# A change to a kernel

A Trainium2 kernel in raw Bass. Each change is traced through the code before it is run; then its result is given, and at the end why.

## The inputs

From the reference program:

~~~python
D_MODEL = 1024
BATCH = 1
SEQ = 1024
DEPTH = 1
N_MIXERS = 2
N_HGRN = (DEPTH + N_MIXERS - 1) // N_MIXERS
N_CONV = DEPTH // N_MIXERS
HGRN_EXPAND = 128
HGRN_HEADS = D_MODEL // HGRN_EXPAND
HGRN_DK = HGRN_EXPAND
HGRN_FDIM = HGRN_HEADS * HGRN_DK
HGRN_DV = D_MODEL // HGRN_HEADS
HGRN_CHUNK = 64
CONV_WIDTH = 31
FFN_CONV_WIDTH = 3
D_FF = 2816
N_MOD = 6
EPS = 1e-6
kernel_name = "hybrid_hgrn2_conformer_convffn_adaln"
_drawn_inputs = setup_inputs
def setup_inputs(seed: int = 0) -> dict:
    key = jax.random.key(seed)
    ks = jax.random.split(key, 24)
    D, F = D_MODEL, D_FF
    nrm = lambda k, shape, s: jax.random.normal(k, shape, jnp.float32) * s
    return {
        "x": nrm(ks[0], (BATCH, SEQ, D), 1.0),
        "c": nrm(ks[1], (BATCH, D), 1.0),
        "ada_w": nrm(ks[2], (DEPTH, D, N_MOD * D), 0.5 * D ** -0.5),
        "ada_b": nrm(ks[3], (DEPTH, N_MOD * D), 0.02),
        "pre_mix_g": 1.0 + nrm(ks[4], (DEPTH, D), 0.02),
        "post_mix_g": 1.0 + nrm(ks[5], (DEPTH, D), 0.02),
        "pre_ffn_g": 1.0 + nrm(ks[6], (DEPTH, D), 0.02),
        "post_ffn_g": 1.0 + nrm(ks[7], (DEPTH, D), 0.02),
        "hgrn_w_in": nrm(ks[8], (N_HGRN, D, 2 * HGRN_FDIM + 2 * D), D ** -0.5),
        "hgrn_lb_logits": nrm(ks[9], (DEPTH + 1, HGRN_FDIM), 1.0),
        "hgrn_gnorm_g": 1.0 + nrm(ks[10], (N_HGRN, HGRN_DV), 0.02),
        "hgrn_w_out": nrm(ks[11], (N_HGRN, D, D), D ** -0.5),
        "conv_w_in": nrm(ks[12], (N_CONV, D, 2 * D), D ** -0.5),
        "conv_b_in": nrm(ks[13], (N_CONV, 2 * D), 0.02),
        "conv_dw_w": nrm(ks[14], (N_CONV, CONV_WIDTH, D), CONV_WIDTH ** -0.5),
        "conv_dw_b": nrm(ks[15], (N_CONV, D), 0.02),
        "conv_ln_g": 1.0 + nrm(ks[16], (N_CONV, D), 0.02),
        "conv_ln_b": nrm(ks[17], (N_CONV, D), 0.02),
        "conv_w_out": nrm(ks[18], (N_CONV, D, D), D ** -0.5),
        "conv_b_out": nrm(ks[19], (N_CONV, D), 0.02),
        "ffn_w_up": nrm(ks[20], (DEPTH, D, 2 * F), D ** -0.5),
        "ffn_dw_w": nrm(ks[21], (DEPTH, FFN_CONV_WIDTH, 2 * F), FFN_CONV_WIDTH ** -0.5),
        "ffn_dw_b": nrm(ks[22], (DEPTH, 2 * F), 0.02),
        "ffn_w_down": nrm(ks[23], (DEPTH, F, D), F ** -0.5),
    }
def setup_inputs(seed=0):
    import zlib
    import numpy as np
    out = dict(_drawn_inputs(seed))
    spreads = {}
    factors = {'pre_mix_g': 7.453,
     'post_mix_g': 8.0,
     'pre_ffn_g': 20.739,
     'post_ffn_g': 34.09,
     'hgrn_gnorm_g': 8.0,
     'ffn_dw_b': 21.505}
    for name, (base, spread) in spreads.items():
        noise = np.random.default_rng([zlib.crc32(name.encode()), seed]).standard_normal(out[name].shape)
        drawn = base * np.exp(spread * noise) if base else spread * noise
        out[name] = __import__('jax').numpy.asarray(drawn.astype(out[name].dtype))
    for name, factor in factors.items():
        out[name] = (out[name] * factor).astype(out[name].dtype)
    return out
~~~

## The kernel

This version passes the check below. Parts that the changes do not touch are left out, as marked.

~~~python
from contextlib import ExitStack
import concourse.bass as bass
from concourse import mybir
ALU = mybir.AluOpType
ACT = mybir.ActivationFunctionType
F32 = mybir.dt.float32
F32R = mybir.dt.float32r
I32 = mybir.dt.int32
AX_X = mybir.AxisListType.X
P = 128
EPS = 1e-6
BANK = 512
class Tally:
    def __init__(self):
        self.base, self.n = 0, 0
# ... lines 16 to 22 left out
        self.base, self.n = base, 0
def hybrid_layer(nc, x, c, ada_w, ada_b, pre_mix_g, post_mix_g, pre_ffn_g, post_ffn_g,
                 w_in, lb_logits, gnorm_g, w_out, w_up, dw_w, dw_b, w_down, out):
    T, D = x.shape[1], x.shape[2]
    NT = T // P
    KD = D // P
    H = KD
    F = w_down.shape[1]
    FT = F // P
    TH = T // BANK
    LEVELS = 7
    AC = BANK
    JH = KD // 2
    START_PIECES = 2 * D // AC
    PIECES = 6 * D // AC
# ... lines 38 to 40 left out
    ada_cols = ada_w.rearrange("l (j p) n -> p (l j) n", p=P)
    w_in_cols = w_in.rearrange("l (k p) n -> p (l k) n", p=P)
    w_out_rows = w_out.rearrange("l (k p) n -> (l k) p n", p=P)
    w_up_cols = w_up.rearrange("l (k p) n -> p (l k) n", p=P)
    w_down_rows = w_down.rearrange("l (k p) n -> (l k) p n", p=P)
# ... lines 46 to 48 left out
    with ctx:
        def sb(name, shape, dt=F32, where=None):
            return (where or ctx).enter_context(nc.sbuf_tensor(name, shape, dt))
        def sem(name):
            return ctx.enter_context(nc.semaphore(name))
# ... lines 54 to 56 left out
        minus_half = sb("minus_half", [P, 8])
        VR = 5 * KD + 1
        vec_cols = sb("vec_cols", [P, VR])
# ... lines 60 to 62 left out
        ffn_scale = sb("ffn_scale", [P, KD])
        ffn_shift = sb("ffn_shift", [P, KD])
        low = sb("low", [P, H])
        high = sb("high", [P, H])
        cond = sb("cond", [P, KD])
        tiny = sb("tiny", [P, 8, 8])
        stat = sb("stat", [P, 8, 8])
        mod_rows = sb("mod_rows", [P, 4, D])
        mod_flat = mod_rows[:, :, :].rearrange("p v d -> p (v d)")
        early = ExitStack()
        hT = sb("hT", [P, 2, KD, T], F32R, early)
# ... lines 74 to 95 stand in the diff
        h_f32 = [q_dec, k_dec]
# ... lines 97 to 105 stand in the diff
        up_split = sb("up_split", [P, 2, 2, KD, P], F32R, up)
        up_raw = sb("up_raw", [P, 2, KD, P], F32, up)
        act = sb("act", [P, FT, T], F32, up)
        conv_a, conv_b, sig_a = mod_rows[:, 0, :], mod_rows[:, 1, :], mod_rows[:, 2, :]
        up.close()
        early.close()
# ... lines 112 to 118 stand in the diff
        down.close()
        ps = ctx.enter_context(nc.psum_tensor("ps", [P, 8, BANK], F32))
        def pair(n):
            return ps[:, 2 * n:2 * n + 2, :].rearrange("p a b -> p (a b)")
        vec_in = sem("vec_in")
# ... lines 124 to 136 stand in the diff
        consts_made = sem("consts_made")
# ... lines 138 to 152 left out
        ada_used = sem("ada_used")
        ada_summed = sem("ada_summed")
        ada_spread = sem("ada_spread")
        ada_rowed = sem("ada_rowed")
        mod_turned = sem("mod_turned")
        mods_made = sem("mods_made")
        w_hi = sem("w_hi")
        w_lo = sem("w_lo")
        projected = sem("projected")
        sig_done = sem("sig_done")
        sig_used = sem("sig_used")
# ... lines 164 to 177 left out
        o_turned = sem("o_turned")
        head_out = sem("head_out")
        wo_hi = sem("wo_hi")
        wo_lo = sem("wo_lo")
        o_hi = [sem(f"o_hi{q}") for q in range(2)]
        o_lo = [sem(f"o_lo{q}") for q in range(2)]
        o_used = [sem(f"o_used{q}") for q in range(2)]
# ... lines 185 to 197 left out
        conved = [sem(f"conved{s}") for s in range(2)]
# ... lines 199 to 201 left out
        a_lo = sem("a_lo")
        wd_hi = sem("wd_hi")
        wd_lo = sem("wd_lo")
        downed = sem("downed")
        y_bank = sem("y_bank")
        out_squared = sem("out_squared")
        left_kept = sem("left_kept")
        out_mean = sem("out_mean")
        out_rooted = sem("out_rooted")
# ... lines 211 to 213 left out
        def _(sp):
# ... lines 215 to 222 left out
            def load_w(n, col):
# ... lines 224 to 268 stand in the diff
            with sp.Fori(0, NT // 2 - 1) as ii:
                for u in range(2):
                    sp.wait_ge(x1_made, 2 * ii + u + 1)
                    sp.dma_start(x1_rows[2 * ii + u], mod_rows[:, 1 + u, :]).then_inc(x1_stored[u], 16)
                    sp.dma_start(slabs[:, 1 + u, :], x_rows[2 * ii + u + 2]).then_inc(xt_in[u], 16)
# ... lines 274 to 276 left out
            for u in range(2):
                sp.wait_ge(x1_made, NT - 1 + u)
                sp.dma_start(x1_rows[NT - 2 + u], mod_rows[:, 1 + u, :]).then_inc(x1_stored[u], 16)
            with sp.Fori(0, FT - 1) as j:
                for s in range(2):
                    sp.wait_ge(up_lo[s], j + 1)
# ... lines 283 to 304 stand in the diff
                if t + 2 < NT:
# ... lines 306 to 309 left out
        def _(pool):
# ... lines 311 to 333 left out
            with pool.Fori(0, H) as h:
                pool.wait_ge(o_mean, h + 1)
                pool.tensor_tensor(stat[:, 1, :], tiny[:, 1, :], minus_half[:, :], ALU.pow).then_inc(rooted, 1)
            with pool.Fori(0, NT) as i:
                pool.wait_ge(y_mean, i + 1)
                pool.tensor_tensor(stat[:, 2, 0:1], tiny[:, 2, 0:1], minus_half[:, 0:1],
                                   ALU.pow).then_inc(rooted, 1)
# ... lines 341 to 349 stand in the diff
            for i in range(NT):
# ... lines 351 to 357 stand in the diff
            sa.activation(cond[:, :], vec_cols[:, 0:KD], ACT.Sigmoid).then_inc(c_sig, 1)
            def split_w(n, s, load):
                sa.wait_ge(w_in_arrived[s], 16 * load)
                if not isinstance(n, int) or n >= 2:
                    sa.wait_ge(projected, n - 1)
                sa.activation(w_split[:, s, 0, :, :], w_raw[:, s, :, :], ACT.Copy).then_inc(w_hi, 1)
# ... lines 364 to 372 stand in the diff
                sa.wait_ge(x_turned, k + 1)
                if k >= 2:
                    sa.wait_ge(h_split, k - 1)
                sa.activation(h_f32[k % 2][:, :], pair(k % 2), ACT.Identity, bias=mix_shift[:, k:k + 1],
                              scale=mix_scale[:, k:k + 1]).then_inc(h_scaled, 1)
# ... lines 378 to 404 left out
            with sa.Fori(0, H - 1) as h:
# ... lines 406 to 409 left out
                split_w(4 * h + 5, 1, 2 * h + 3)
                head_keys(h)
                ada_row(START_PIECES + h, h)
# ... lines 413 to 433 stand in the diff
                sa.activation(o_split[:, q, 0, :, :],
                              oT[:, q * (KD // 2):(q + 1) * (KD // 2), bass.ts(i, P)],
                              ACT.Copy).then_inc(o_hi[q], 1)
# ... lines 437 to 445 left out
            def norm_x1(i, u):
                sa.wait_ge(x1_made, i + 1)
                sa.activation(pair(3), mod_rows[:, 1 + u, :], ACT.Square,
                              accum_out=tiny[:, 7, 0:1]).then_inc(x1_squared, 1)
                if not isinstance(i, int) or i > 0:
                    sa.wait_ge(h2_split, i)
                sa.wait_ge(rooted, 1 + H + 2 * i + 2)
# ... lines 453 to 460 stand in the diff
            norm_x1(0, 0)
            def mixer_tile(i, u):
                split_o(i + 1, 0)
# ... lines 464 to 501 left out
            with sa.Fori(1, FT - 1) as j:
# ... lines 503 to 505 left out
                first_tap(j, 1, conv_b)
# ... lines 507 to 518 stand in the diff
                              accum_out=tiny[:, half, t:t + 1]).then_inc(out_squared, 1)
            sa.wait_ge(upped[1], FT)
            sa.wait_ge(gated, 2)
# ... lines 522 to 540 stand in the diff
                square_out(1, t)
        @block.vector
        def _(ve):
            own = Tally()
            def link(ins):
                ins.then_inc(dve_own, own.up())
                ve.wait_ge(dve_own, own.now)
# ... lines 548 to 570 left out
            def split_w(n, s):
                ve.wait_ge(w_hi, n + 1)
                ve.tensor_tensor(w_split[:, s, 1, :, :], w_raw[:, s, :, :], w_split[:, s, 0, :, :].bitcast(F32),
                                 ALU.subtract).then_inc(w_lo, 1)
# ... lines 575 to 586 stand in the diff
                                                          in1=acc, op0=ALU.mult, op1=ALU.add)
                        if j == JH - 1:
                            ins.then_inc(ada_used, 1)
                            ve.wait_ge(ada_used, 2 * p + s + 1)
# ... lines 591 to 605 stand in the diff
            for k in range(KD):
                ve.wait_ge(h_scaled, k + 1)
                link(ve.tensor_copy(hT[:, 0, k, :], h_f32[k % 2][:, :]))
# ... lines 609 to 649 left out
            def head_start(h):
                ve.wait_ge(sig_used, 3 * h + 1)
                ve.tensor_scalar(k_dec[:, :], f_dec[:, :], -1.0, 1.0, ALU.mult, ALU.add)
                ve.wait_ge(sig_done, 3 * h + 2)
                ve.tensor_tensor(q_act[:, :], pair(1), gate[:, :], ALU.mult).then_inc(sig_used, 1)
                ve.wait_ge(sig_used, 3 * h + 2)
                ve.tensor_tensor(q_dec[:, :], q_act[:, :], f_dec[:, :], ALU.mult).then_inc(decayed, 1)
                split_w(4 * h + 3, 1)
                for n in (1, 2):
                    take_level(h, n)
            def gate_out(h):
                ve.wait_ge(sig_done, 3 * h + 3)
                ve.tensor_tensor(g_act[:, :], pair(1), gate[:, :], ALU.mult).then_inc(sig_used, 1)
            def head_states(h):
                tot = total(LEVELS)
                kv = pair(2).rearrange("p (c d) -> p c d", d=P)
                ve.wait_ge(chunk_kv, h + 1)
                link(ve.tensor_copy(states[:, 0, :], kv[:, 0, :]))
                for ch in range(1, NT - 1):
                    ins = ve.scalar_tensor_tensor(out=states[:, ch, :], in0=states[:, ch - 1, :],
                                                  scalar=tot[:, ch:ch + 1], in1=kv[:, ch, :],
                                                  op0=ALU.mult, op1=ALU.add)
                    if ch < NT - 2:
                        link(ins)
                ins.then_inc(states_ready, 1)
            def head_norm(h):
                o = pair(3).rearrange("p (c d) -> p c d", d=P)
                ve.wait_ge(o_squared, h + 1)
                link(ve.reduce_sum(tiny[:, 2, :], tok[:, :, :], axis=AX_X))
                ve.tensor_scalar(tiny[:, 1, :], tiny[:, 2, :], 1.0 / P, EPS, ALU.mult, ALU.add).then_inc(o_mean, 1)
                ve.wait_ge(rooted, h + 2)
                ve.tensor_tensor(tok[:, :, :], o, stat[:, 1, :].unsqueeze(2).broadcast_to((P, NT, P)),
                                 ALU.mult).then_inc(o_normed, 1)
            def head_end(h):
                ve.wait_ge(o_turned, h + 1)
                ve.wait_ge(sig_used, 3 * h + 3)
                ve.scalar_tensor_tensor(out=oT[:, h, :], in0=pair(2), scalar=vec_cols[:, 5 * KD:VR],
                                        in1=g_act[:, :], op0=ALU.mult, op1=ALU.mult).then_inc(head_out, 1)
# ... lines 688 to 692 left out
            with ve.Fori(0, H - 1) as h:
# ... lines 694 to 704 left out
                head_end(h)
                ve.wait_ge(ada_summed, START_PIECES + h + 1)
                ada_piece(START_PIECES + h + 1)
# ... lines 708 to 733 stand in the diff
                                 oT[:, q * (KD // 2):(q + 1) * (KD // 2), bass.ts(i, P)],
                                 o_split[:, q, 0, :, :].bitcast(F32), ALU.subtract).then_inc(o_lo[q], 1)
            def make_x1(i, u, times):
                x1 = mod_rows[:, 1 + u, :]
                ve.wait_ge(y_squared, i + 1)
                ve.tensor_scalar(tiny[:, 2, 0:1], tiny[:, 6, 0:1], 1.0 / D, EPS,
                                 ALU.mult, ALU.add).then_inc(y_mean, 1)
                if not isinstance(times, int) or times > 0:
# ... lines 742 to 747 left out
            def mean_x1(i):
                ve.wait_ge(x1_squared, i + 1)
                ve.tensor_scalar(tiny[:, 3, 0:1], tiny[:, 7, 0:1], 1.0 / D, EPS,
                                 ALU.mult, ALU.add).then_inc(x1_mean, 1)
            def split_h2(i):
                h2 = norm_tile.rearrange("p (k t) -> p k t", t=P)
                hi, lo = hT[:, 0, :, bass.ts(i, P)], hT[:, 1, :, bass.ts(i, P)]
                ve.wait_ge(h2_scaled, i + 1)
# ... lines 756 to 762 stand in the diff
            mean_x1(0)
            def mixer_tile(i, u, times):
                split_o(i + 1, 0)
# ... lines 766 to 770 left out
            base, per = own.now, 4
# ... lines 772 to 802 left out
            base, per = own.now, 3
            with ve.Fori(0, FT - 1) as j:
# ... lines 805 to 809 left out
                gate_ffn(j)
# ... lines 811 to 854 stand in the diff
            PARTS = ((HI, HI), (HI, LO), (LO, HI))
            def turn(dst, src, n=P):
                return pe.transpose(dst, src, ident[0:n, 0:n])
            pe.wait_ge(consts_made, 3 + LEVELS + 1)
# ... lines 859 to 861 left out
            for t in range(4):
                last = turn(ps[:, 5, 2 * FT * t:2 * FT * (t + 1)], dw_rows[:, t, :], 2 * FT)
            last.then_inc(dw_turned, 1)
            def spread(p):
                pe.wait_ge(ada_summed, p + 1)
                if not isinstance(p, int) or p > 0:
                    pe.wait_ge(ada_rowed, p)
                pe.matmul(ps[:, 6, :], ones[:, :], ada_acc[:, :], start=True, stop=True).then_inc(ada_spread, 1)
# ... lines 870 to 876 stand in the diff
                spread(p)
            pe.wait_ge(ada_rowed, START_PIECES)
# ... lines 879 to 881 left out
            for k in range(KD):
                if k >= 2:
                    pe.wait_ge(h_scaled, k - 1)
                for i in range(NT):
                    last = turn(pair(k % 2)[:, i * P:(i + 1) * P], x_sb[:, i, k * P:(k + 1) * P])
                last.then_inc(x_turned, 1)
            def project_quarter(s, half, kh, done=None):
                for k in range(kh * (KD // 2), (kh + 1) * (KD // 2)):
                    for n, (a, b) in enumerate(PARTS):
                        last = pe.matmul(ps[:, 2 * s + half, :], w_split[:, s, a, k, :],
# ... lines 892 to 946 left out
            def turn_outputs(h):
                pe.wait_ge(o_normed, h + 1)
                for ch in range(NT):
                    last = turn(chunk(pair(2), ch), tok[:, ch, :])
                last.then_inc(o_turned, 1)
# ... lines 952 to 997 left out
            last_head = H - 1
            head_first_half(last_head)
# ... lines 1000 to 1038 stand in the diff
                    for n, (a, b) in enumerate(PARTS):
                        last = pe.matmul(ps[:, 2 * s + half, :], up_split[:, s, a, k, :],
# ... lines 1041 to 1055 left out
            with pe.Fori(1, FT) as j:
                for s in range(2):
                    pe.wait_ge(up_lo[s], j + 1)
# ... lines 1059 to 1088 stand in the diff
        "hgrn_lb_logits", "hgrn_gnorm_g", "hgrn_w_out", "ffn_w_up", "ffn_dw_w", "ffn_dw_b", "ffn_w_down"]
def kernel(**inputs):
# ... lines 1091 to 1105 left out
~~~

## The check

Each version is built for the chip and then run in the instruction-level simulator with its race detector on. The run must end, and the outputs must be finite and agree with the reference within bounds. A version can fail by a data race, a semaphore race, a deadlock, NaN or inf, wrong values, a read of memory that it has not written, or a refusal by the build. The simulator fills memory that was never written with NaN and refuses most reads of bytes that still belong to an earlier tile.

## Change 1, to the kernel above

~~~diff
--- before.py
+++ after.py
@@ -74,22 +74,29 @@
         mixer = ExitStack()
         oT = sb("oT", [P, H, T], F32, mixer)
         head = ExitStack()
-        w_split = sb("w_split", [P, 2, 2, KD, P], F32R, head)
         w_raw = sb("w_raw", [P, 2, KD, P], F32, head)
         ada_raw = sb("ada_raw", [P, 2, JH, AC], F32, head)
-        f_dec = sb("f_dec", [P, T], F32, head)
-        q_act = sb("q_act", [P, T], F32, head)
-        gate = sb("gate", [P, T], F32, head)
-        ada_acc = sb("ada_acc", [P, AC], F32, head)
-        ada_bias = sb("ada_bias", [1, AC], F32, head)
-        k_dec = sb("k_dec", [P, T], F32, head)
-        q_dec = sb("q_dec", [P, T], F32, head)
-        v_tok = sb("v_tok", [P, NT, P], F32, head)
-        tok = sb("tok", [P, NT, P], F32, head)
-        scores = sb("scores", [P, T], F32, head)
-        g_act = sb("g_act", [P, T], F32, head)
-        totals = sb("totals", [P, T], F32, head)
-        states = sb("states", [P, NT - 1, P], F32, head)
+        w_split = sb("w_split", [P, 2, 2, KD, P], F32R, head)
+        late = ExitStack()
+        f_dec = sb("f_dec", [P, T], F32, late)
+        q_act = sb("q_act", [P, T], F32, late)
+        gate = sb("gate", [P, T], F32, late)
+        k_dec = sb("k_dec", [P, T], F32, late)
+        totals = sb("totals", [P, T], F32, late)
+        v_tok = sb("v_tok", [P, NT, P], F32, late)
+        scores = sb("scores", [P, T], F32, late)
+        q_dec = sb("q_dec", [P, T], F32, late)
+        tok = sb("tok", [P, NT, P], F32, late)
+        g_act = sb("g_act", [P, T], F32, late)
+        states = sb("states", [P, NT - 1, P], F32, late)
+        ada_acc = sb("ada_acc", [P, AC], F32, late)
+        ada_bias = sb("ada_bias", [1, AC], F32, late)
+        late.close()
+        start = ExitStack()
+        ada_more = sb("ada_more", [P, 3, JH, AC], F32, start)
+        start.close()
+        ada_slot = [ada_raw[:, 0], ada_raw[:, 1], ada_more[:, 0], ada_more[:, 1], ada_more[:, 2]]
+        start_bias = mod_flat[0:1, 2 * D:4 * D]
         x_sb = oT
         vec_rows = tok[0:VR, 0, :]
         dw_rows = g_act[0:2 * FT, 0:4 * P].rearrange("n (t p) -> n t p", t=4)
@@ -97,9 +104,13 @@
         head.close()
         project = ExitStack()
         slabs = sb("slabs", [P, 3, D], F32, project)
-        wo_split = sb("wo_split", [P, KD, 2, D], F32R, project)
+        WO_EARLY = 5
+        wo_early = sb("wo_early", [P, WO_EARLY, 2, D], F32R, project)
         o_split = sb("o_split", [P, 2, 2, KD // 2, P], F32R, project)
+        wo_late = sb("wo_late", [P, KD - WO_EARLY, 2, D], F32R, project)
         norm_tile = slabs[:, 0, :]
+        def wo_split(k, part):
+            return wo_early[:, k, part, :] if k < WO_EARLY else wo_late[:, k - WO_EARLY, part, :]
         project.close()
         mixer.close()
         up = ExitStack()
@@ -112,7 +123,7 @@
         down = ExitStack()
         a_split = sb("a_split", [P, 2, 2, T], F32R, down)
         wd_split = sb("wd_split", [P, 2, 2, BANK], F32R, down)
-        wd_raw = sb("wd_raw", [P, 2, BANK], F32, down)
+        wd_raw = sb("wd_raw", [P, 4, BANK], F32, down)
         y_left = sb("y_left", [P, NT, BANK], F32, down)
         x1_in = sb("x1_in", [P, 2, D], F32, down)
         out_sb = sb("out_sb", [P, 2, D], F32, down)
@@ -124,13 +135,15 @@
         dw_in = sem("dw_in")
         x_in = [sem(f"x_in{i}") for i in range(NT)]
         w_in_arrived = [sem(f"w_in_arrived{s}") for s in range(2)]
+        start_in = [sem(f"start_in{m}") for m in range(2 * START_PIECES)]
+        start_bias_in = sem("start_bias_in")
         ada_in = [sem(f"ada_in{s}") for s in range(2)]
         post_in = sem("post_in")
-        wo_in = [sem(f"wo_in{s}") for s in range(3)]
+        wo_in = [sem(f"wo_in{s}") for s in range(2)]
         xt_in = [sem(f"xt_in{u}") for u in range(2)]
         x1_stored = [sem(f"x1_stored{u}") for u in range(2)]
         up_in = [sem(f"up_in{s}") for s in range(2)]
-        wd_in = [sem(f"wd_in{s}") for s in range(2)]
+        wd_in = [sem(f"wd_in{s}") for s in range(4)]
         x1_back = [sem(f"x1_back{u}") for u in range(2)]
         out_stored = [sem(f"out_stored{u}") for u in range(2)]
         pool_own = sem("pool_own")
@@ -224,45 +237,49 @@
                 sp.dma_start(w_raw[:, n % 2, :, :], w_in_cols[:, :, col]).then_inc(w_in_arrived[n % 2], 16)
             def load_piece(p, k):
                 for s in range(2):
-                    if not isinstance(k, int) or k > 0:
-                        sp.wait_ge(ada_used, 2 * k - 1 + s)
+                    sp.wait_ge(ada_used, 2 * p - 1 + s)
                     sp.dma_start(ada_raw[:, s, :, :],
                                  ada_cols[:, s * JH:(s + 1) * JH, bass.ts(p, AC)]).then_inc(ada_in[s], 16)
                     if s == 1:
-                        if not isinstance(k, int) or k > 0:
-                            sp.wait_ge(ada_summed, k)
+                        sp.wait_ge(ada_summed, p)
                         sp.dma_start(ada_bias[:, :], ada_b[:, bass.ts(p, AC)]).then_inc(ada_in[1], 16)
             for i in range(NT):
                 sp.dma_start(x_sb[:, i, :], x_rows[i]).then_inc(x_in[i], 16)
+            sp.dma_start(start_bias, ada_b[:, 0:2 * D]).then_inc(start_bias_in, 16)
+            for m in range(2 * START_PIECES):
+                if m >= len(ada_slot):
+                    sp.wait_ge(ada_used, m - len(ada_slot) + 1)
+                sp.dma_start(ada_slot[m % len(ada_slot)],
+                             ada_cols[:, m % 2 * JH:(m % 2 + 1) * JH, m // 2 * AC:(m // 2 + 1) * AC]
+                             ).then_inc(start_in[m], 16)
             load_w(0, slice(F_COL, F_COL + P))
             load_w(1, slice(Q_COL, Q_COL + P))
-            for p in range(START_PIECES):
-                load_piece(p, p)
             sp.wait_ge(w_lo, 1)
             load_w(2, slice(I_COL, I_COL + P))
             sp.wait_ge(w_lo, 2)
             load_w(3, slice(G_COL, G_COL + P))
-            load_piece(START_PIECES, START_PIECES)
+            load_piece(START_PIECES, 0)
             with sp.Fori(0, H - 1) as h:
                 sp.wait_ge(w_lo, 4 * h + 3)
                 load_w(0, bass.ds(F_COL + P + h * P, P))
                 sp.wait_ge(w_lo, 4 * h + 4)
                 load_w(1, bass.ds(Q_COL + P + h * P, P))
-                load_piece(h + START_PIECES + 1, h + START_PIECES + 1)
+                load_piece(h + START_PIECES + 1, h + 1)
                 sp.wait_ge(w_lo, 4 * h + 5)
                 load_w(0, bass.ds(I_COL + P + h * P, P))
                 sp.wait_ge(w_lo, 4 * h + 6)
                 load_w(1, bass.ds(G_COL + P + h * P, P))
-            sp.wait_ge(projected, 4 * H)
-            sp.dma_start(slabs[:, 0, :], post_mix_g.broadcast_to((P, D))).then_inc(post_in, 16)
-            sp.dma_start(slabs[:, 1, :], post_ffn_g.broadcast_to((P, D))).then_inc(post_in, 16)
+            sp.wait_ge(w_lo, 4 * H)
+            sp.wait_ge(ada_summed, PIECES)
             for k in range(KD):
-                s = (k + 2) % 3
-                if k in (1, 2):
-                    sp.wait_ge(mods_made, 2 + k)
-                if k >= 3:
-                    sp.wait_ge(wo_lo, k - 2)
-                sp.dma_start(slabs[:, s, :], w_out_rows[k]).then_inc(wo_in[s], 16)
+                if k >= 2:
+                    sp.wait_ge(wo_lo, k - 1)
+                sp.dma_start(slabs[:, 1 + k % 2, :], w_out_rows[k]).then_inc(wo_in[k % 2], 16)
+                if k == 1:
+                    sp.dma_start(slabs[:, 0, :], post_mix_g.broadcast_to((P, D))).then_inc(post_in, 16)
+                if k == 3:
+                    sp.wait_ge(mods_made, 2)
+                    sp.dma_start(slabs[:, 0, :], post_ffn_g.broadcast_to((P, D))).then_inc(post_in, 16)
             sp.wait_ge(wo_lo, KD)
             sp.dma_start(slabs[:, 1, :], x_rows[0]).then_inc(xt_in[0], 16)
             sp.dma_start(slabs[:, 2, :], x_rows[1]).then_inc(xt_in[1], 16)
@@ -283,22 +300,25 @@
                     sp.dma_start(up_raw[:, s, :, :],
                                  w_up_cols[:, :, bass.ds(s * F + P + j * P, P)]).then_inc(up_in[s], 16)
             sp.wait_ge(upped[1], FT)
-            for s in range(2):
-                sp.dma_start(wd_raw[:, s, :], w_down_rows[s, :, 0:BANK]).then_inc(wd_in[s], 16)
+            for kk in range(4):
+                sp.dma_start(wd_raw[:, kk, :], w_down_rows[kk, :, 0:BANK]).then_inc(wd_in[kk], 16)
             for u in range(2):
                 sp.wait_ge(x1_stored[u], 16 * NT // 2)
                 sp.dma_start(x1_in[:, u, :], x1_rows[u]).then_inc(x1_back[u], 16)
-            with sp.Fori(0, FT // 2 - 1) as kk:
-                for s in range(2):
-                    sp.wait_ge(wd_lo, 2 * kk + s + 1)
-                    sp.dma_start(wd_raw[:, s, :], w_down_rows[2 * kk + s + 2, :, 0:BANK]).then_inc(wd_in[s], 16)
+            with sp.Fori(1, FT // 4) as m:
+                for s in range(4):
+                    sp.wait_ge(wd_lo, 4 * m + s - 3)
+                    sp.dma_start(wd_raw[:, s, :], w_down_rows[4 * m + s, :, 0:BANK]).then_inc(wd_in[s], 16)
             for s in range(2):
-                sp.wait_ge(wd_lo, FT - 1 + s)
-                sp.dma_start(wd_raw[:, s, :], w_down_rows[s, :, BANK:D]).then_inc(wd_in[s], 16)
-            with sp.Fori(0, FT // 2 - 1) as kk:
-                for s in range(2):
-                    sp.wait_ge(wd_lo, FT + 2 * kk + s + 1)
-                    sp.dma_start(wd_raw[:, s, :], w_down_rows[2 * kk + s + 2, :, BANK:D]).then_inc(wd_in[s], 16)
+                sp.wait_ge(wd_lo, FT + s - 5)
+                sp.dma_start(wd_raw[:, s, :], w_down_rows[FT - 2 + s, :, 0:BANK]).then_inc(wd_in[s], 16)
+            for s in range(2):
+                sp.wait_ge(wd_lo, FT + s - 3)
+                sp.dma_start(wd_raw[:, 2 + s, :], w_down_rows[s, :, BANK:D]).then_inc(wd_in[2 + s], 16)
+            with sp.Fori(0, FT // 4) as m:
+                for s in range(4):
+                    sp.wait_ge(wd_lo, FT + 4 * m + s - 1)
+                    sp.dma_start(wd_raw[:, s, :], w_down_rows[4 * m + s + 2, :, BANK:D]).then_inc(wd_in[s], 16)
             for t in range(NT):
                 sp.wait_ge(out_made, t + 1)
                 sp.dma_start(out_rows[t], out_sb[:, t % 2, :]).then_inc(out_stored[t % 2], 16)
@@ -341,9 +361,9 @@
                 pool.wait_ge(x1_mean, i + 1)
                 pool.tensor_tensor(stat[:, 3, 0:1], tiny[:, 3, 0:1], minus_half[:, 0:1],
                                    ALU.pow).then_inc(rooted, 1)
-            for t in range(NT):
-                pool.wait_ge(out_mean, t + 1)
-                pool.tensor_tensor(stat[:, 4, t:t + 1], tiny[:, 4, t:t + 1], minus_half[:, 0:1],
+            for t in range(0, NT, 2):
+                pool.wait_ge(out_mean, t // 2 + 1)
+                pool.tensor_tensor(stat[:, 4, t:t + 2], tiny[:, 4, t:t + 2], minus_half[:, 0:2],
                                    ALU.pow).then_inc(out_rooted, 1)
         @block.scalar
         def _(sa):
@@ -351,7 +371,7 @@
                 sa.wait_ge(x_in[i], 16)
                 if i > 0:
                     sa.wait_ge(x_squared, i)
-                sa.activation(q_dec[:, :], x_sb[:, i, :], ACT.Square,
+                sa.activation(pair(0), x_sb[:, i, :], ACT.Square,
                               accum_out=tiny[:, 5, i:i + 1]).then_inc(x_squared, 1)
             sa.wait_ge(lb_shifted, 1)
             sa.activation(stat[:, 5:7, :], stat[:, 5:7, :], ACT.Exp).then_inc(lb_exp, 1)
@@ -364,9 +384,10 @@
             def ada_row(p, dst):
                 sa.wait_ge(ada_spread, p + 1)
                 sa.activation(mod_flat[:, bass.ts(dst, AC)], ps[:, 6, :], ACT.Copy).then_inc(ada_rowed, 1)
-            split_w(0, 0, 1)
-            split_w(1, 1, 1)
             for p in range(START_PIECES):
+                if p == START_PIECES - 1:
+                    split_w(0, 0, 1)
+                    split_w(1, 1, 1)
                 ada_row(p, p)
             sa.wait_ge(mods_made, 1)
             for k in range(KD):
@@ -413,21 +434,21 @@
                 sigmoid_f(h + 1)
                 head_square(h)
                 split_w(4 * h + 6, 0, 2 * h + 4)
+            def split_wo(k):
+                sa.wait_ge(wo_in[k % 2], 16 * (k // 2 + 1))
+                sa.activation(wo_split(k, 0), slabs[:, 1 + k % 2, :], ACT.Copy).then_inc(wo_hi, 1)
             head_front(H - 1)
+            split_wo(0)
             head_values(H - 1)
+            split_wo(1)
             sigmoid_g(H - 1)
+            split_wo(2)
             head_keys(H - 1)
+            split_wo(3)
             ada_row(PIECES - 1, H - 1)
+            sa.wait_ge(sig_used, 3 * H)
+            split_wo(4)
             head_square(H - 1)
-            for k in range(KD):
-                s = (k + 2) % 3
-                sa.wait_ge(wo_in[s], 16 * (k // 3 + 1))
-                if k == 0:
-                    sa.wait_ge(sig_used, 3 * H)
-                    sa.wait_ge(ada_rowed, PIECES)
-                if k == 4:
-                    sa.wait_ge(head_out, H)
-                sa.activation(wo_split[:, k, 0, :], slabs[:, s, :], ACT.Copy).then_inc(wo_hi, 1)
             def split_o(i, q):
                 if not isinstance(i, int) or i > 0:
                     sa.wait_ge(o_used[q], i)
@@ -453,8 +474,13 @@
                 sa.activation(norm_tile, mod_rows[:, 1 + u, :], ACT.Copy,
                               scale=stat[:, 3, 0:1]).then_inc(x1_normed, 1)
             split_o(0, 0)
+            split_wo(5)
+            sa.wait_ge(o_turned, H)
+            split_wo(6)
+            sa.wait_ge(head_out, H)
             split_o(0, 1)
-            sa.wait_ge(mods_made, 5)
+            split_wo(7)
+            sa.wait_ge(mods_made, 4)
             split_o(1, 0)
             square_y(0, 0)
             split_o(1, 1)
@@ -507,12 +533,13 @@
                 split_up(j + 1, 1)
             first_tap(FT - 1, 0, conv_a)
             sigmoid_a(FT - 1)
-            def split_down(kk, k, s, load):
+            def split_down(kk, k, r, load):
+                s = r % 2
                 if not isinstance(kk, int) or kk >= 2:
                     sa.wait_ge(downed, kk - 1)
                 sa.activation(a_split[:, s, 0, :], act[:, k, :], ACT.Copy).then_inc(a_hi, 1)
-                sa.wait_ge(wd_in[s], 16 * load)
-                sa.activation(wd_split[:, s, 0, :], wd_raw[:, s, :], ACT.Copy).then_inc(wd_hi, 1)
+                sa.wait_ge(wd_in[r], 16 * load)
+                sa.activation(wd_split[:, s, 0, :], wd_raw[:, r, :], ACT.Copy).then_inc(wd_hi, 1)
             def square_out(half, t):
                 sa.wait_ge(y_bank, half * NT + t + 1)
                 sa.activation(y_left[:, t, :] if half == 0 else out_sb[:, t % 2, 0:BANK], ps[:, t, :], ACT.Square,
@@ -522,19 +549,21 @@
             split_down(0, 0, 0, 1)
             split_down(1, 1, 1, 1)
             first_tap(FT - 1, 1, conv_b)
-            with sa.Fori(1, FT // 2 - 1) as kk:
-                for s in range(2):
-                    split_down(2 * kk + s, 2 * kk + s, s, kk + 1)
+            split_down(2, 2, 2, 1)
+            split_down(3, 3, 3, 1)
+            with sa.Fori(1, FT // 4) as m:
+                for r in range(4):
+                    split_down(4 * m + r, 4 * m + r, r, m + 1)
             sa.wait_ge(gated, FT)
-            split_down(FT - 2, FT - 2, 0, FT // 2)
-            split_down(FT - 1, FT - 1, 1, FT // 2)
-            split_down(FT, 0, 0, FT // 2 + 1)
+            split_down(FT - 2, FT - 2, 0, FT // 4 + 1)
+            split_down(FT - 1, FT - 1, 1, FT // 4 + 1)
+            split_down(FT, 0, 2, FT // 4 + 1)
             for t in range(NT):
                 square_out(0, t)
-            split_down(FT + 1, 1, 1, FT // 2 + 1)
-            with sa.Fori(1, FT // 2) as kk:
-                for s in range(2):
-                    split_down(FT + 2 * kk + s, 2 * kk + s, s, kk + (FT // 2 + 1))
+            split_down(FT + 1, 1, 3, FT // 4 + 1)
+            with sa.Fori(0, FT // 4) as m:
+                for r in range(4):
+                    split_down(FT + 2 + 4 * m + r, 4 * m + r + 2, r, m + (FT // 4 + 2))
             for t in range(NT):
                 if t >= 2:
                     sa.wait_ge(out_stored[t % 2], 16 * (t // 2))
@@ -575,12 +604,11 @@
             def ada_piece(p):
                 acc = ada_acc[:, :]
                 for s in range(2):
-                    ve.wait_ge(ada_in[s], 16 * (s + 1) * (p + 1))
+                    ve.wait_ge(ada_in[s], 16 * (s + 1) * (p + (1 - START_PIECES)))
                     for j in range(JH):
                         k = s * JH + j
                         if k == 0:
-                            if not isinstance(p, int) or p > 0:
-                                ve.wait_ge(ada_spread, p)
+                            ve.wait_ge(ada_spread, p)
                             ins = ve.tensor_scalar(acc, ada_raw[:, s, j, :], cond[:, k:k + 1], None, ALU.mult)
                         else:
                             ins = ve.scalar_tensor_tensor(out=acc, in0=ada_raw[:, s, j, :], scalar=cond[:, k:k + 1],
@@ -591,15 +619,40 @@
                         else:
                             link(ins)
                 ve.tensor_tensor(ada_acc[0:1, :], ada_acc[0:1, :], ada_bias[:, :], ALU.add).then_inc(ada_summed, 1)
-            split_w(0, 0)
-            split_w(1, 1)
+            def start_piece(p):
+                acc = ada_acc[:, :]
+                for s in range(2):
+                    m = 2 * p + s
+                    ve.wait_ge(start_in[m], 16)
+                    for j in range(JH):
+                        k = s * JH + j
+                        src = ada_slot[m % len(ada_slot)][:, j, :]
+                        if k == 0:
+                            if p > 0:
+                                ve.wait_ge(ada_spread, p)
+                            ins = ve.tensor_scalar(acc, src, cond[:, k:k + 1], None, ALU.mult)
+                        else:
+                            ins = ve.scalar_tensor_tensor(out=acc, in0=src, scalar=cond[:, k:k + 1],
+                                                          in1=acc, op0=ALU.mult, op1=ALU.add)
+                        if j == JH - 1:
+                            ins.then_inc(ada_used, 1)
+                            ve.wait_ge(ada_used, m + 1)
+                        else:
+                            link(ins)
+                if p == 0:
+                    ve.wait_ge(start_bias_in, 16)
+                ve.tensor_tensor(ada_acc[0:1, :], ada_acc[0:1, :], start_bias[:, p * AC:(p + 1) * AC],
+                                 ALU.add).then_inc(ada_summed, 1)
             for p in range(START_PIECES):
                 if p > 0:
                     ve.wait_ge(ada_summed, p)
-                ada_piece(p)
+                if p == START_PIECES - 1:
+                    split_w(0, 0)
+                    split_w(1, 1)
+                start_piece(p)
             def modulation(shift, scale, gain):
-                ve.tensor_copy(shift[:, :], ps[:, 5, 0:KD])
-                return ve.scalar_tensor_tensor(out=scale[:, :], in0=ps[:, 5, KD:2 * KD], scalar=1.0, in1=gain,
+                ve.tensor_copy(shift[:, :], ps[:, 7, 0:KD])
+                return ve.scalar_tensor_tensor(out=scale[:, :], in0=ps[:, 7, KD:2 * KD], scalar=1.0, in1=gain,
                                                op0=ALU.add, op1=ALU.mult)
             ve.wait_ge(mod_turned, 1)
             modulation(mix_shift, mix_scale, vec_cols[:, KD:2 * KD]).then_inc(mods_made, 1)
@@ -708,26 +761,33 @@
                 assert own.n == per
             own.restart(base + (H - 1) * per)
             last = H - 1
+            def split_wo(k):
+                ve.wait_ge(wo_hi, k + 1)
+                ve.tensor_tensor(wo_split(k, 1), slabs[:, 1 + k % 2, :], wo_split(k, 0).bitcast(F32),
+                                 ALU.subtract).then_inc(wo_lo, 1)
             head_start(last)
             for n in range(3, LEVELS + 1):
                 take_level(last, n)
+                if n == 4:
+                    split_wo(0)
+                if n == 5:
+                    ve.wait_ge(post_in, 16)
+                    ve.tensor_tensor(mod_rows[:, 0, :], mod_rows[:, 0, :], slabs[:, 0, :],
+                                     ALU.mult).then_inc(mods_made, 1)
+                if n == 6:
+                    split_wo(1)
             gate_out(last)
+            split_wo(2)
             head_states(last)
-            head_norm(last)
-            head_end(last)
             ve.wait_ge(mod_turned, 2)
             modulation(ffn_shift, ffn_scale, vec_cols[:, 2 * KD:3 * KD]).then_inc(mods_made, 1)
+            split_wo(3)
+            head_norm(last)
+            split_wo(4)
             ve.wait_ge(post_in, 32)
             ve.wait_ge(ada_rowed, PIECES)
-            ve.tensor_tensor(mod_rows[:, 0, :], mod_rows[:, 0, :], slabs[:, 0, :], ALU.mult).then_inc(mods_made, 1)
-            ve.tensor_tensor(mod_rows[:, 3, :], mod_rows[:, 3, :], slabs[:, 1, :], ALU.mult).then_inc(mods_made, 1)
-            for k in range(KD):
-                s = (k + 2) % 3
-                ve.wait_ge(wo_hi, k + 1)
-                ve.tensor_tensor(wo_split[:, k, 1, :], slabs[:, s, :], wo_split[:, k, 0, :].bitcast(F32),
-                                 ALU.subtract).then_inc(wo_lo, 1)
-            ve.wait_ge(mods_made, 4)
-            ve.memset(tiny[:, 3, 0:1], 1.0).then_inc(mods_made, 1)
+            ve.tensor_tensor(mod_rows[:, 3, :], mod_rows[:, 3, :], slabs[:, 0, :], ALU.mult).then_inc(mods_made, 1)
+            head_end(last)
             def split_o(i, q):
                 ve.wait_ge(o_hi[q], i + 1)
                 ve.tensor_tensor(o_split[:, q, 1, :, :],
@@ -756,7 +816,10 @@
                 link(ve.tensor_copy(hi, h2))
                 ve.tensor_tensor(lo, h2, hi.bitcast(F32), ALU.subtract).then_inc(h2_split, 1)
             split_o(0, 0)
+            split_wo(5)
+            split_wo(6)
             split_o(0, 1)
+            split_wo(7)
             split_o(1, 0)
             make_x1(0, 0, 0)
             split_o(1, 1)
@@ -811,44 +874,51 @@
                 assert own.n == per
             own.restart(base + (FT - 1) * per)
             more_taps(FT - 1, 0, conv_a)
-            def split_down(kk, k, s):
+            def split_down(kk, k, r):
+                s = r % 2
                 ve.wait_ge(a_hi, kk + 1)
                 ve.tensor_tensor(a_split[:, s, 1, :], act[:, k, :], a_split[:, s, 0, :].bitcast(F32),
                                  ALU.subtract).then_inc(a_lo, 1)
                 ve.wait_ge(wd_hi, kk + 1)
-                ve.tensor_tensor(wd_split[:, s, 1, :], wd_raw[:, s, :], wd_split[:, s, 0, :].bitcast(F32),
+                ve.tensor_tensor(wd_split[:, s, 1, :], wd_raw[:, r, :], wd_split[:, s, 0, :].bitcast(F32),
                                  ALU.subtract).then_inc(wd_lo, 1)
             split_down(0, 0, 0)
             split_down(1, 1, 1)
             more_taps(FT - 1, 1, conv_b)
             gate_ffn(FT - 1)
-            with ve.Fori(1, FT // 2) as kk:
-                for s in range(2):
-                    split_down(2 * kk + s, 2 * kk + s, s)
-            split_down(FT, 0, 0)
+            split_down(2, 2, 2)
+            split_down(3, 3, 3)
+            with ve.Fori(1, FT // 4) as m:
+                for r in range(4):
+                    split_down(4 * m + r, 4 * m + r, r)
+            split_down(FT - 2, FT - 2, 0)
+            split_down(FT - 1, FT - 1, 1)
+            split_down(FT, 0, 2)
             g2 = mod_rows[:, 3, :]
             for t in range(NT):
                 ve.wait_ge(out_squared, t + 1)
                 ve.tensor_tensor(y_left[:, t, :], ps[:, t, :], g2[:, 0:BANK], ALU.mult).then_inc(left_kept, 1)
-            split_down(FT + 1, 1, 1)
-            with ve.Fori(1, FT // 2) as kk:
-                for s in range(2):
-                    split_down(FT + 2 * kk + s, 2 * kk + s, s)
+            split_down(FT + 1, 1, 3)
+            with ve.Fori(0, FT // 4) as m:
+                for r in range(4):
+                    split_down(FT + 2 + 4 * m + r, 4 * m + r + 2, r)
             def finish(t):
                 o, x1 = out_sb[:, t % 2, :], x1_in[:, t % 2, :]
-                ve.wait_ge(out_rooted, t + 1)
+                ve.wait_ge(out_rooted, t // 2 + 1)
                 ve.wait_ge(x1_back[t % 2], 16 * (t // 2 + 1))
                 ve.scalar_tensor_tensor(out=o[:, 0:BANK], in0=y_left[:, t, :], scalar=stat[:, 4, t:t + 1],
                                         in1=x1[:, 0:BANK], op0=ALU.mult, op1=ALU.add)
                 ve.scalar_tensor_tensor(out=o[:, BANK:D], in0=o[:, BANK:D], scalar=stat[:, 4, t:t + 1],
                                         in1=x1[:, BANK:D], op0=ALU.mult, op1=ALU.add).then_inc(out_made, 1)
-            for t in range(NT):
-                ve.wait_ge(out_squared, NT + t + 1)
-                link(ve.tensor_tensor(tiny[:, 5, t:t + 1], tiny[:, 0, t:t + 1], tiny[:, 1, t:t + 1], ALU.add))
-                ve.tensor_scalar(tiny[:, 4, t:t + 1], tiny[:, 5, t:t + 1], 1.0 / D, EPS,
+            for t in range(0, NT, 2):
+                for u in range(2):
+                    ve.wait_ge(out_squared, NT + t + u + 1)
+                    ve.tensor_tensor(out_sb[:, u, BANK:D], ps[:, t + u, :], g2[:, BANK:D], ALU.mult)
+                link(ve.tensor_tensor(tiny[:, 5, t:t + 2], tiny[:, 0, t:t + 2], tiny[:, 1, t:t + 2], ALU.add))
+                ve.tensor_scalar(tiny[:, 4, t:t + 2], tiny[:, 5, t:t + 2], 1.0 / D, EPS,
                                  ALU.mult, ALU.add).then_inc(out_mean, 1)
-                link(ve.tensor_tensor(out_sb[:, t % 2, BANK:D], ps[:, t, :], g2[:, BANK:D], ALU.mult))
-                finish(t)
+                for u in range(2):
+                    finish(t + u)
         @block.tensor
         def _(pe):
             HI, LO = 0, 1
@@ -870,7 +940,7 @@
             def turn_mods(row):
                 for v in range(2):
                     for k in range(KD):
-                        last = turn(ps[:, 5, v * KD + k:v * KD + k + 1],
+                        last = turn(ps[:, 7, v * KD + k:v * KD + k + 1],
                                     mod_rows[0:1, row + v, k * P:(k + 1) * P], 1)
                 last.then_inc(mod_turned, 1)
             for p in range(START_PIECES):
@@ -1000,39 +1070,39 @@
             turn_keys(last_head)
             keys_values(last_head)
             spread(PIECES - 1)
+            pe.wait_ge(ada_rowed, PIECES)
+            turn_mods(1)
+            pe.wait_ge(mods_made, 3)
             outputs(last_head)
-            turn_outputs(last_head)
-            pe.wait_ge(ada_rowed, PIECES)
-            pe.wait_ge(head_out, H)
-            turn_mods(1)
-            def mix_out(i, u, first=False):
-                if first:
-                    pe.wait_ge(mods_made, 2)
-                for q in range(2):
-                    pe.wait_ge(o_lo[q], i + 1)
-                    for kq in range(KD // 2):
-                        k = q * (KD // 2) + kq
-                        if first:
-                            pe.wait_ge(wo_lo, k + 1)
-                        for half in range(2):
-                            for n, (a, b) in enumerate(PARTS):
-                                last = pe.matmul(ps[:, 2 * u + half, :], o_split[:, q, a, kq, :],
-                                                 wo_split[:, k, b, half * BANK:(half + 1) * BANK],
-                                                 start=(k == 0 and n == 0), stop=(k == KD - 1 and n == 2))
-                    last.then_inc(o_used[q], 1)
+            def mix_out(i, u, q, first=False):
+                pe.wait_ge(o_lo[q], i + 1)
+                for kq in range(KD // 2):
+                    k = q * (KD // 2) + kq
+                    if first:
+                        pe.wait_ge(wo_lo, k + 1)
+                    for half in range(2):
+                        for n, (a, b) in enumerate(PARTS):
+                            last = pe.matmul(ps[:, 2 * u + half, :], o_split[:, q, a, kq, :],
+                                             wo_split(k, b)[:, half * BANK:(half + 1) * BANK],
+                                             start=(k == 0 and n == 0), stop=(k == KD - 1 and n == 2))
+                last.then_inc(o_used[q], 1)
             def turn_x1(i):
                 pe.wait_ge(x1_normed, i + 1)
                 for k in range(KD):
                     last = turn(chunk(pair(2), k), chunk(norm_tile, k))
                 last.then_inc(x1_turned, 1)
-            mix_out(0, 0, True)
-            mix_out(1, 1)
+            mix_out(0, 0, 0, True)
+            turn_outputs(last_head)
+            mix_out(0, 0, 1, True)
+            for q in range(2):
+                mix_out(1, 1, q)
             turn_x1(0)
             with pe.Fori(0, NT // 2 - 1) as ii:
                 for u in range(2):
                     i = 2 * ii + 2 + u
                     pe.wait_ge(x1_made, 2 * ii + u + 1)
-                    mix_out(i, u)
+                    for q in range(2):
+                        mix_out(i, u, q)
                     turn_x1(i - 1)
             def up_half(s, half, done=None):
                 for k in range(KD):
@@ -1059,30 +1129,34 @@
                     pe.wait_ge(conved[s], j)
                     up_half(s, 0)
                     up_half(s, 1, upped[s])
-            def down_step(kk, s, start=False, stop=False, half=0):
-                pe.wait_ge(a_lo, kk + 1)
+            def down_tile(s, t, start, stop):
+                for n, (a, b) in enumerate(PARTS):
+                    last = pe.matmul(ps[:, t, :], a_split[:, s, a, t * P:(t + 1) * P], wd_split[:, s, b, :],
+                                     start=(start and n == 0), stop=(stop and n == 2))
+                return last
+            def down_step(kk, s):
                 pe.wait_ge(wd_lo, kk + 1)
                 for t in range(NT):
-                    if start and half == 1:
-                        pe.wait_ge(left_kept, t + 1)
-                    if start and half == 0 and t in (0, 2):
-                        pe.wait_ge(conved[t // 2], FT)
-                    for n, (a, b) in enumerate(PARTS):
-                        last = pe.matmul(ps[:, t, :], a_split[:, s, a, t * P:(t + 1) * P], wd_split[:, s, b, :],
-                                         start=(start and n == 0), stop=(stop and n == 2))
-                    if stop:
-                        last.then_inc(y_bank, 1)
-                if not stop:
-                    last.then_inc(downed, 1)
+                    last = down_tile(s, t, False, False)
+                last.then_inc(downed, 1)
             def down_half(half):
                 base = half * FT
-                down_step(base, 0, start=True, half=half)
+                pe.wait_ge(wd_lo, base + 1)
+                for t in range(NT):
+                    if half == 1:
+                        pe.wait_ge(left_kept, t + 1)
+                    elif t in (0, 2):
+                        pe.wait_ge(conved[t // 2], FT)
+                    last = down_tile(0, t, True, False)
+                last.then_inc(downed, 1)
                 down_step(base + 1, 1)
                 with pe.Fori(1, FT // 2 - 1) as kk:
                     for s in range(2):
                         down_step(base + 2 * kk + s, s)
-                down_step(base + FT - 2, 0)
-                down_step(base + FT - 1, 1, stop=True)
+                pe.wait_ge(wd_lo, base + FT)
+                for t in range(NT):
+                    down_tile(0, t, False, False)
+                    down_tile(1, t, False, True).then_inc(y_bank, 1)
             down_half(0)
             down_half(1)
 _INS = ["x", "c", "ada_w", "ada_b", "pre_mix_g", "post_mix_g", "pre_ffn_g", "post_ffn_g", "hgrn_w_in",
~~~

### Trace

1. The hunks in order, with T=1024, NT=KD=H=8, FT=22, AC=512, JH=4, START_PIECES=4, PIECES=12.
   - SBUF: the head buffers are reordered. `ada_more` (24 KiB) lies over the first `late` tensors, and `start_bias` is rows 2 and 3 of `mod_rows`.
   - SBUF: `wo_split` becomes `wo_early` (k 0..4) and `wo_late` (k 5..7), with `o_split` between them.
   - SBUF: `wd_raw` grows from 2 to 4 slots.
   - Semaphores: `start_in[8]` and `start_bias_in` are new, `wo_in` has 2, `wd_in` has 4.
   - SP: start loads use five slots, `load_piece` has new waits, `w_out` alternates slabs 1 and 2, the gains use slab 0, and down weights use four slots.
   - Pool: the output roots are taken in pairs.
   - ACT: squares go to `pair(0)`. `split_wo` is spread over the last head, and `split_down` takes r.
   - DVE: `start_piece`, modulation from bank 7, `split_wo` among the levels, `mods_made` ending at 4, output rows finished in pairs.
   - PE: `turn_mods` uses bank 7 and moves before `outputs(last_head)`. `mix_out` is cut by q, `turn_outputs(last_head)` moves between the two q parts, and the last two down steps are merged.

2. Does `ada_more` touch something live? Offsets from the base of `head` in KiB: `w_raw` 0-8, `ada_raw` 8-24, `w_split` 24-40, `f_dec` 40, `q_act` 44, `gate` 48, `k_dec` 52, `totals` 56, `v_tok` 60, `scores` 64, `q_dec` 68, `tok` 72, `g_act` 76, `states` 80-83.5, `ada_acc` to 85.5, `ada_bias` to 87.5. `ada_more` is 40-64. `vec_rows` (`tok`), `dw_rows` (`g_act`) and `ada_acc` are outside it. `k_dec` is first written as `h_f32[1]` after `mods_made` 1, which follows every start piece. It closes.

3. Start slots: m=5 goes into slot 0 after `ada_used >= 1`, m=6 into slot 1 after 2, m=7 into slot 2 after 3, and each count is the previous user's. `load_piece(4, 0)` waits for 7 and 8; slot 0's last use (m=5) gave 6 and slot 1's (m=6) gave 7. DVE then expects `ada_in[0] >= 16` and `ada_in[1] >= 32` for p=4, which are one weight load, and one weight load plus one bias. At p=3, `split_w(0, 0)` on DVE needs ACT past `ada_row(2)`, which needs `ada_summed` 3, and `start_piece(2)` has already given that. No cycle.

4. `start_bias` occupies rows 2 and 3; `ada_row(0..3)` writes rows 0 and 1. It is read before piece 8 writes row 2. The square into `pair(0)` precedes ACT's `ada_rowed` increments, and PE turns x into `pair(0)` only after `ada_rowed >= 4`. ScalarE's queue is strict FIFO by the Trainium skill's PSUM page. It closes.

5. The project overlay in KiB: slabs 0-12, `wo_early` 12-52 (k=0 at 12, k=1 at 20, k=2 at 28, k=3 at 36, k=4 at 44), `o_split` 52-60, `wo_late` 60-84.
   - SP starts after `w_lo >= 32` and `ada_summed >= 12`, so `w_raw` and `ada_raw` are dead.
   - ACT puts k=1 after `head_values`, k=2 after `sigmoid_g`, k=3 after `head_keys`, and k=4 after `sig_used >= 24`.
   - k=5 (`v_tok`, `scores`) follows `head_square`, hence the outputs. k=6 (`q_dec`, `tok`) waits for `o_turned >= 8`, and k=7 (`g_act`, `states`, the start of `ada_acc`) follows `head_out >= 8`.
   
   The readers in `take_level` and the head's PE functions are left out; nothing printed contradicts these placements.

6. Are the slab loads of `w_out` safe? k=2 waits `wo_lo >= 1`, k=3 waits 2, k=7 waits 6, each the preceding user of the same slab. The counts in `wo_in[k % 2]` are 16*(k//2+1): k=4 asks 48, after three loads. Slab 0 takes `post_mix_g`, is consumed at n=5 (`mods_made` 2), then takes `post_ffn_g`; `post_in` 16 and 32 are unambiguous.

7. Can the last head run up to `outputs`? ACT performs `split_wo(3)` (load needs `wo_lo` 2, given at n=6), then `ada_row(11)`. PE then meets `pe.wait_ge(ada_rowed, PIECES)`, issues `turn_mods(1)` and waits `mods_made >= 3`. DVE, after `head_states`, waits `mod_turned` 2 and gives `mods_made` 3 before its own `split_wo(3)`. PE proceeds to `outputs`. ACT's `split_wo(4)` needs `wo_lo` 3, given after `gate_out`, and `head_square` then gives `o_squared` 8. DVE's `head_norm` gives `o_normed` 8. No stop so far on the printed lines. Bank 7's earlier readers within the last head are in left-out lines.

8. What does PE do after `outputs(last_head)`? The printed order is `mix_out(0, 0, 0, True)`, `turn_outputs(last_head)`, `mix_out(0, 0, 1, True)`. The first call begins with `pe.wait_ge(o_lo[q], i + 1)`, that is `o_lo[0] >= 1`. Who gives it? Only DVE's `split_o`, with `.then_inc(o_lo[q], 1)`. Its first call is `split_o(0, 0)`.

9. Where is DVE's `split_o(0, 0)`? Its order is `head_norm(last)`, `split_wo(4)`, waits for `post_in` 32 and `ada_rowed` 12, the multiply of row 3, `head_end(last)`, and then `split_o(0, 0)`. `head_end(7)` opens with `ve.wait_ge(o_turned, h + 1)`, so `o_turned >= 8`. The only increment is `last.then_inc(o_turned, 1)` in `turn_outputs`, once per head: heads 0..6 make 7. The eighth is in `turn_outputs(last_head)`, which stands behind PE's wait in step 8.

10. Can either wait be met another way? In the old order PE ran `turn_outputs(last_head)` directly after `outputs`, and the diff removes that call. ACT can issue `split_o(0, 0)` and give `o_hi[0]` 1, but that does not raise `o_lo[0]`. ACT itself then gets through `split_wo(5)` at most and stops at `sa.wait_ge(o_turned, H)`. PE waits for DVE's `o_lo[0]` and DVE waits for PE's `o_turned`. The cycle holds for every timing, since each wait stands in front of the needed instruction in its own engine's stream.

11. The down phase, briefly. `down` is 16+8+8+16+8+8 = 64 KiB, exactly `hT`'s size. In the first half, the loop loads rows 4..19, then 20 and 21 into slots 0 and 1, and the second half starts in slots 2 and 3. For row 4, `wd_lo >= 1` frees slot 0; for row 20, `wd_lo >= 17` frees it after step 16. ACT asks 16*6 for row 20 in slot 0, the sixth load. The merged last step waits `wd_lo >= base + 22`, covering both splits. The paired mean is given as `out_mean` t//2+1 and matches Pool's loop. These close, though the run does not get there.

12. The forecast: the moved `turn_outputs(last_head)` makes a certain circular wait between PE (`o_lo[0] >= 1`) and DVE (`o_turned >= 8`) in the last head. The buffer overlays, counts and start pieces traced above show no earlier fault on the printed lines; bank 7 in the last head is only partly visible and is at most a possible fault. A hang is expected first.

Verdict before the run: it deadlocks (chance of passing: 3 in 100).

### Result

The version deadlocked.

~~~text
DeadlockException: Deadlock detected!
simulate(): machine quiescent with 7 timeline(s) still parked — deadlock:
  Core 0: PE waits for DVE, DVE waits for PE.
  The program has branches, so an instruction said to be still to come may never run.
  Core 0: PE is stuck at I-2934 (EventSemaphore, just before kernel.py:1085): o_lo0 (Sem188) is 0 and must be >= 1. DVE I-1582 (TensorTensor, kernel.py:793) would add 1, but comes 2 instructions after I-1579, where DVE is stuck; 5 more instructions would add to it.
  Core 0: DVE is stuck at I-1579 (EventSemaphore, just before kernel.py:739): o_turned (Sem182) is 7 and must be >= 8. PE I-2970 (Matmult, kernel.py:927) would add 1, but comes 32 instructions after I-2934, where PE is stuck.
  Core 0: ACT is stuck at I-639 (EventSemaphore, just before kernel.py:439): o_turned (Sem182) is 7 and must be >= 8. PE I-2970 (Matmult, kernel.py:927) would add 1, but comes 32 instructions after I-2934, where PE is stuck.
  Core 0: PL is stuck at I-440 (TensorTensor, kernel.py:359): y_mean (Sem193) is 0 and must be >= 1. DVE I-1594 (TensorScalarPtr, kernel.py:799) would add 1, but comes 8 instructions after I-1579, where DVE is stuck; 5 more instructions would add to it.
  Core 0: SP is stuck at I-172 (DMACopy, kernel.py:277): wo_lo (Sem185) is 5 and must be >= 6. DVE I-1584 (TensorTensor, kernel.py:766) would add 1, but comes 3 instructions after I-1579, where DVE is stuck; 2 more instructions would add to it.
~~~

## Trying a fix

Steps 8-10 found it: PE awaits `o_lo0` 1, DVE `o_turned` 8. Move `head_end(last)` behind `split_o(0, 0)`, which reads only heads 0..3. Step 11 missed another: the merged steps omit `downed`; it reaches 20, while `split_down(FT, 0, 2, ...)` needs 21. Mend both.

~~~diff
--- before.py
+++ after.py
@@ -788,5 +788,4 @@
             ve.wait_ge(ada_rowed, PIECES)
             ve.tensor_tensor(mod_rows[:, 3, :], mod_rows[:, 3, :], slabs[:, 0, :], ALU.mult).then_inc(mods_made, 1)
-            head_end(last)
             def split_o(i, q):
                 ve.wait_ge(o_hi[q], i + 1)
@@ -817,4 +816,5 @@
                 ve.tensor_tensor(lo, h2, hi.bitcast(F32), ALU.subtract).then_inc(h2_split, 1)
             split_o(0, 0)
+            head_end(last)
             split_wo(5)
             split_wo(6)
@@ -1149,4 +1149,6 @@
                         pe.wait_ge(conved[t // 2], FT)
                     last = down_tile(0, t, True, False)
+                    if half == 1 and t == 0:
+                        last.then_inc(downed, 1)
                 last.then_inc(downed, 1)
                 down_step(base + 1, 1)
@@ -1156,5 +1158,7 @@
                 pe.wait_ge(wd_lo, base + FT)
                 for t in range(NT):
-                    down_tile(0, t, False, False)
+                    last = down_tile(0, t, False, False)
+                    if t == NT - 1:
+                        last.then_inc(downed, 1)
                     down_tile(1, t, False, True).then_inc(y_bank, 1)
             down_half(0)
~~~

`o_lo[0]` now precedes `head_end(last)`, so PE can reach `turn_outputs(last_head)`. In the down phase, step 20 gives `downed` 21; the next half's first tile gives 22, after step 21's reads. The loop then ends at 42, enough for split 43. `o_split` q=0 overlays `k_dec`, and `mix_out` takes banks 0 and 1 earlier; their last readers are likely finished before `outputs`. Left-out uses remain the main risk. Chance of passing: 82 in 100.

The patched version passed the check.

The run confirms that the check passes with both mends together; it tested neither alone, nor ran on a chip. The patch cures both circular waits and keeps `mix_out(0, 0, 0, True)` ahead of `turn_outputs(last_head)`. It gives up only having `head_end(last)` before `split_o(0, 0)` on DVE. Calling `turn_outputs(last_head)` first on PE would mend that cycle too, but undo the move. The forecast on `o_split` and banks 0 and 1 rested on left-out lines.

## Why change 1 failed

Each engine meets its waits in stream order, so a wait that stands before the increment another engine needs can close a circle at any timing; the code and the message give this rule. Before the change `turn_outputs(last_head)` came right after `outputs(last_head)`, ahead of `mix_out`. The Trainium skill's hang page names unsatisfiable semaphore waits as a cause of hangs, so a chip would hang too (not run).

The second fault follows from counting: when steps are merged, the increments that later waits count must still be given. Both halves are affected. With only the first half's missing increment restored, the second half's loop would end at `downed` 41, while split 43 needs 42 and the merged step waits for that split, so an increment inside that step would come too late. The increment after the second half's first tile supplies the difference, behind the last reads of slot 1 in PE's order.

The trace in hindsight. The forecast was right, and steps 8 to 10 decided it by the true cause. Step 11 is false: "These close". The merged last step drops the `downed` increment of step FT-2, so half 0 gives 1 + 1 + 18 = 20. ACT's `split_down(FT, 0, 2, ...)` waits `downed >= 21`, and PE's second half needs that split before it can add more. This is a second certain deadlock by the printed lines, masked by the first; no run showed it by itself.

Step 7's "No stop so far on the printed lines" is confirmed by PE, stuck only at `o_lo0`. Bank 7 in step 7 and the overlay readers in step 5 rested on left-out lines; the first run got past `turn_mods(1)` on PE but stopped before `split_wo(6)`. The patched version ran through all of them with the race detector quiet, which does not settle them for the chip.

To carry over. When a call is moved later in any engine's stream, list each wait that now stands before it and check that the increments these waits need do not stand, on another engine, behind a wait on that call. When steps are merged, recount every semaphore whose increment disappeared or moved against its later waits, and check that the merged step's own wait does not need an increment that comes only after it.
